# A change to a kernel

A Trainium2 kernel in Tile. Each change is traced through the code before it is run; then its result is given, and at the end why.

## The inputs

From the reference program:

~~~python
D_MODEL = 1024
BATCH = 1
SEQ = 2048
DEPTH = 1
DEC_BATCH = 8
DEC_SEQ = 1
PAST_LEN = 16384
PAGE_SIZE = 128
D_MIX = D_MODEL
C_CONV = D_MIX // 2
CONV_WIDTH = 31
DN_HEADS = 4
DN_DK = (D_MIX - C_CONV) // DN_HEADS
DN_DV = DN_DK
DN_QK = DN_HEADS * DN_DK
DN_V = DN_HEADS * DN_DV
QKV_COLS = 2 * DN_QK + DN_V
SHORT_CONV = 4
DN_CHUNK = 64
N_MEM = 256
MEM_HEADS = 4
MEM_HD = D_MODEL // MEM_HEADS
D_FF = -(-8 * D_MODEL // (3 * 256)) * 256
O_GLU_A = 0
O_GLU_B = C_CONV
O_QKV = 2 * C_CONV
O_Z = O_QKV + QKV_COLS
O_BETA = O_Z + DN_V
O_DECAY = O_BETA + DN_HEADS
IN_COLS = O_DECAY + DN_HEADS
kernel_name = 'hymba_conformer_gdn_memxattn_step'
~~~

The reference program's inputs, by name, type and shape:

~~~text
x_prompt: float32 [1, 2048, 1024]
x_sample: float32 [8, 1, 1024]
mem_prompt: float32 [1, 256, 1024]
cache_conv: float32 [1, 8, 30, 512]
state_short_conv: float32 [1, 8, 3, 1536]
state_delta: float32 [1, 8, 4, 128, 128]
cache_mem_k: float32 [1, 8, 256, 4, 256]
cache_mem_v: float32 [1, 8, 256, 4, 256]
norm_mix: float32 [1, 1024]
w_in: float32 [1, 1024, 3080]
conv_w: float32 [1, 31, 512]
conv_b: float32 [1, 512]
conv_ln_g: float32 [1, 512]
conv_ln_b: float32 [1, 512]
sc_w: float32 [1, 4, 1536]
a_log: float32 [1, 4]
dt_bias: float32 [1, 4]
dn_norm: float32 [1, 128]
w_out: float32 [1, 1024, 1024]
norm_mem_q: float32 [1, 1024]
norm_mem_kv: float32 [1, 1024]
w_mq: float32 [1, 1024, 1024]
w_mk: float32 [1, 1024, 1024]
w_mv: float32 [1, 1024, 1024]
w_mo: float32 [1, 1024, 1024]
norm_ffn: float32 [1, 1024]
w_gate: float32 [1, 1024, 2816]
w_up: float32 [1, 1024, 2816]
w_down: float32 [1, 2816, 1024]
norm_f: float32 [1024]
~~~

## The kernel

This version passes the check below. Parts that the changes do not touch are left out, as marked.

~~~python
from contextlib import ExitStack
import concourse.bass as bass
import concourse.tile as tile
from concourse import mybir
from concourse.masks import make_identity
from concourse._compat import with_exitstack
F32 = mybir.dt.float32
F32R = mybir.dt.float32r
AF = mybir.ActivationFunctionType
ALU = mybir.AluOpType
AX = mybir.AxisListType
P = 128
# ... lines 13 to 15 left out
TB = 512
# ... lines 17 to 26 left out
MH = 4
MD = 256
DFF = 2816
NF = DFF // P
# ... lines 31 to 33 left out
HALO = 32
SLACK = 2000.0
VEC = (
    ("norm_mix", KC), ("norm_mem_q", KC), ("norm_mem_kv", KC), ("norm_ffn", KC), ("conv_b", 4), ("conv_ln_g", 4),
    ("conv_ln_b", 4), ("dn_norm", 1), ("norm_f", KC),
)
PAIRS = [(b, b + 1) for b in range(0, NB, 2)]
NG = NF // 2
NW = 6
NT2 = 28
NACT = 22
DEC_A = 1
DEC_Q = (0, 13)
DEC_O = (1, 12)
# ... lines 48 to 53 stand in the diff
NPA = 5
DSL = 1000.0
NSL = 300.0
NRAW = 11
class Clock:
    def __init__(self):
        self.at = {"pe": 0.0, "act": 0.0, "dve": 0.0, "pool": 0.0, "sp": 0.0, "dma": 0.0}
        self.ready, self.used = {}, {}
        self.table = None
        self.ring, self.nbank = {}, {"mm": 3, "s": 3, "o": 1, "cv": 1}
        self.held = set()
    def when(self, aps):
        return max([self.ready.get(a.name, 0.0) for a in aps], default=0.0)
    def bank_free(self, tag):
        names, n = self.ring.get(tag, []), self.nbank[tag]
# ... lines 69 to 71 left out
        return self.used[last] + 60 if last in self.used and last not in self.held else float("inf")
    def run(self, eng, ns, ins, out, lat=70.0):
        t = max(self.at[eng], self.when(ins), self.ready.get("free " + out.name, 0.0))
        self.at[eng] = t + ns
        for a in ins:
            self.used[a.name] = max(self.used.get(a.name, 0.0), t + ns)
        self.ready[out.name] = max(self.ready.get(out.name, 0.0), t + ns + lat)
# ... lines 79 to 85 left out
class Engine:
    def __init__(self, real, name, clock):
        self.real, self.name, self.clock = real, name, clock
    def __getattr__(self, op):
        f = getattr(self.real, op)
        def call(**kw):
# ... lines 92 to 94 left out
            src = kw.get("in_", kw.get("in0"))
            n = max(elems(out), elems(src)) if src is not None else elems(out)
            if self.name == "act":
                ns = 80 + 0.86 * n + 93 * (len(ins) - 1) + (60 if kw.get("accum_out") is not None else 0)
                t = SETS.get(kw.get("func"))
# ... lines 100 to 102 left out
            elif self.name == "dve":
                fast = op in ("tensor_copy", "tensor_scalar") and src.space != bass.MemoryType.PSUM
                ptr = any(hasattr(kw.get(k), "shape") for k in ("scalar", "scalar1"))
                ns = (125 if ptr else 65) + n * (6.2 if op == "reciprocal" else 0.53 if fast else 1.05)
            else:
                ns = 300 + n * 165 if kw.get("op") == ALU.pow else 120 + n * (2.2 if op == "tensor_tensor" else 3.4)
            self.clock.run(self.name, ns, ins, out)
            if kw.get("accum_out") is not None:
                self.clock.ready[kw["accum_out"].name] = self.clock.ready[out.name]
            return r
        return call
class Sched:
# ... lines 115 to 121 left out
    def vt(self):
        return self.clock.at["pe"]
    def add(self, gen, slack=-20.0, first=False):
        lane = [gen, self.vt, gen.__name__, slack]
        self.lanes.insert(0 if first else len(self.lanes), lane)
        return lane
    def due(self, w, slack):
        if isinstance(w, tuple):
            kind, n = w
            if kind == "dve":
                return self.clock.at["dve"] <= self.vt + n
            if kind == "ps":
                return self.clock.bank_free(n) <= self.vt + 20
            return self.room[kind]() >= n
        if isinstance(w, list):
            return self.clock.when(w) + slack <= self.vt
        if callable(w):
            return w()
        return w <= self.vt
    def tick(self):
# ... lines 142 to 144 left out
        for lane in list(self.lanes):
            while lane[0] is not None and self.due(lane[1], lane[3]):
                try:
                    w = next(lane[0])
                    if isinstance(w, (int, float)):
                        w = self.vt + max(w, 1.0)
                    elif not (isinstance(w, (tuple, list)) or callable(w)):
# ... lines 152 to 159 left out
    def wait(self, until):
        while self.vt < until:
# ... lines 162 to 164 left out
            if self.vt < until:
                d = min(100.0, until - self.vt)
                self.clock.at["pe"] += d
    def until(self, cond, why):
        t0 = self.vt
        while not cond():
            assert not self.busy
            self.hook()
            self.tick()
            if not cond():
                self.clock.at["pe"] += 50.0
                if self.vt > t0 + 2e6:
                    raise RuntimeError(why)
    def finish(self, *lanes):
        for lane in lanes:
            self.until(lambda: lane[0] is None, "finish " + lane[2])
# ... lines 181 to 186 left out
def hybrid_step(ctx: ExitStack, tc: tile.TileContext, i: dict, o: list):
    nc = tc.nc
    C = Clock()
    V, A, G = Engine(nc.vector, "dve", C), Engine(nc.scalar, "act", C), Engine(nc.gpsimd, "pool", C)
    GS = nc.gpsimd
    S = Sched(C)
    def dma(out, in_, after=0.0):
        nc.sync.dma_start(out=out, in_=in_)
        n = 4
        for x in out.shape:
            n *= x
        C.at["sp"] = max(C.at["sp"] + 60, C.when([in_]), after)
        C.at["dma"] = max(C.at["dma"], C.at["sp"] + 1100) + max(n / 360.0, 60.0)
        C.ready[out.name] = max(C.ready.get(out.name, 0.0), C.at["dma"] + 1650)
        C.used[in_.name] = max(C.used.get(in_.name, 0.0), C.at["dma"])
    def mm(out, lhsT, rhs, start, stop, skip=False):
        n = elems(rhs)
        four = lhsT.dtype == F32 or n < 256
        S.wait(max(C.when([lhsT, rhs]), C.ready.get("free " + out.name, 0.0) if start else 0.0))
        nc.tensor.matmul(out, lhsT, rhs, start=start, stop=stop, skip_group_check=skip)
        C.run("pe", 3 + max(n, 64) * (4 if four else 1) / 2.4, [lhsT, rhs], out, 90.0)
    def transpose(out, in_, identity):
        S.wait(max(C.when([in_]), C.ready.get("free " + out.name, 0.0)))
        nc.tensor.transpose(out, in_, identity)
        C.run("pe", 110.0, [in_], out, 90.0)
    cst = ctx.enter_context(tc.tile_pool(name="cst", bufs=1))
    sm = ctx.enter_context(tc.tile_pool(name="sm", bufs=2))
    wpool = ctx.enter_context(tc.tile_pool(name="wpool", bufs=NW))
    rpool = ctx.enter_context(tc.tile_pool(name="rpool", bufs=NRAW))
# ... lines 216 to 219 left out
    dram = ctx.enter_context(tc.tile_pool(name="dram", bufs=1, space=bass.MemoryType.DRAM))
    W2 = 520
    uid = [0]
    def nm(s):
        uid[0] += 1
        return f"{s}_{uid[0]}"
    live = {"t2": set(), "act": set()}
    S.room = {"t2": lambda: NT2 - len(live["t2"]), "act": lambda: NACT - len(live["act"])}
    def t2(name, shape=(P, TB), dt=F32):
        n = 1
        for x in shape[1:]:
            n *= x
        t = t2pool.tile([P, W2], dt, tag="t2", name=nm(name))
        live["t2"].add(t.name)
        assert len(live["t2"]) <= NT2, sorted(live["t2"])
        v = t[: shape[0], :n]
        if len(shape) == 3:
            v = v.rearrange("p (a b) -> p a b", a=shape[1])
        return v
# ... lines 239 to 243 left out
    def drop(*tiles):
        for t in tiles:
            kind = "t2" if t.name in live["t2"] else "act"
            live[kind].remove(t.name)
    def need(kind, n):
        S.until(lambda: S.room[kind]() >= n, "need " + kind)
    def ps(name, tag="s", shape=(P, TB)):
# ... lines 251 to 253 left out
        t = psum.tile([P, 512], F32, tag=tag, name=nm(name), bufs=C.nbank[tag])
        v = t[: shape[0], :n]
        at = C.bank_free(tag)
        C.ready["free " + v.name] = 0.0 if at == float("inf") else at
        C.ring.setdefault(tag, []).append(v.name)
        if len(shape) == 3:
            v = v.rearrange("p (a b) -> p a b", a=shape[1])
        elif len(shape) == 4:
            v = v.rearrange("p (a b c) -> p a b c", a=shape[1], b=shape[2])
        return v
    def small(name, shape, tag=None, bufs=None, dt=F32):
        return sm.tile(list(shape), dt, tag=tag or name, name=nm(name), bufs=bufs)
    def const(name, shape, dt=F32):
        return cst.tile(list(shape), dt, tag=name, name=name)
# ... lines 268 to 270 left out
    x_first = [t2("xf") for _ in range(KC)]
# ... lines 272 to 275 left out
    for name, n_ in VEC:
        vcol_at[name] = rows
        rows += n_
    vcol_t = const("vcol", [P, rows])
    load_first((0,))
    dma(vcol_t, i["vec"])
    ones = const("ones", [P, P])
    GS.memset(ones, 1.0)
    ident = const("ident", [P, P])
    make_identity(nc, ident)
    ex = const("ex", [P, 13])
    GS.memset(ex[:, 0:4], 0.5)
    GS.memset(ex[:, 4:8], -1.0)
    GS.memset(ex[:, 8:13], -0.5)
    nhalf = ex[:, 8:12]
    def vcol(name, k):
        return vcol_t[:, vcol_at[name] + k : vcol_at[name] + k + 1]
    def vcols(name, n):
# ... lines 294 to 312 stand in the diff
    plan = Plan()
    def cols(w, c0):
        for half in range(2):
            plan.append((w, "c", c0, half))
    def rows_(w, r0s, c0, wd=TB):
        for r in r0s:
            plan.append((w, "r", r, c0))
    CAT = [4, 5, 6, 7, 0, 1, 2, 3]
    STEPS = ("h0", "h1", "h2", "z0", "h3", "z1", "g0", "g1", "z2", "g2", "g3", "z3")
    for pair in PAIRS:
        for st in STEPS:
            k = int(st[1])
            if st[0] == "h":
                at = [O_QKV // P + g + k for g in (H, 0, 2 * H)]
                if k == 0:
                    for half in range(2):
                        plan.extend(("w_in", "c", c0, half) for c0 in at)
# ... lines 330 to 332 left out
            elif st[0] == "z":
# ... lines 334 to 346 left out
    def square_plan(w, order, dec):
        if dec:
            for half in range(2):
                for m in range(2):
                    plan.append((w, "q", m, tuple(order[4 * half : 4 * half + 4])))
        else:
            rows_(w, order, 0)
        for m in range(2 if dec else 4, KC):
            for half in range(2):
                plan.append((w, "q", m, tuple(order[4 * half : 4 * half + 4])))
    def ffn_steps(b):
        steps = [("Q1", 0)]
        hold = HOLD if b == NB - 2 else 0
        for f in range(NF):
            if f and not early:
                steps.append(("Q1", f))
            g = NG - 2 if f == NF - 1 else f // 2 - 1 if f % 2 == 0 and 0 < f < NF - 2 else None
            if g is not None and g >= NG - hold:
                g = None
            dec = [w for w, (db, f0) in (("w_mq", DEC_Q), ("w_mo", DEC_O)) if db == b and f0 <= f < f0 + KC]
            steps += [("P5", f), ("P6", f)]
            steps += [("dec", dec[0], 2 * (f - (DEC_Q if dec[0] == "w_mq" else DEC_O)[1]) + n) for n in range(2) if dec]
            steps += [("Q2", f), ("Q3", f), ("Q7", f)]
            early = g is None and f + 1 < NF
            if early:
                steps.append(("Q1", f + 1))
            if g is not None:
                steps.append(("down", g, 0))
            steps.append(("P4", f))
            if g is not None:
                steps += [("down", g, j) for j in range(1, KC // 2)]
        if not hold and b != NB - 1:
            steps += [("down", NG - 1, j) for j in range(KC // 2)]
        return steps
    PROD = {"P5": 0, "P6": 1, "Q3": 2, "Q7": 3}
    def ffn_key(st, f):
        if st in PROD:
            return ("sums", "c", f, PROD[st])
# ... lines 385 to 412 stand in the diff
        for hp in range(2):
            rows_("wk", range(KC), hp * TB)
        square_plan("vp", list(range(KC)), False)
    out_plan(0)
    att_plan(0)
    out_plan(1)
    for b in range(NB):
        ffn_plan(b)
        if b + 1 < NB:
            att_plan(b + 1)
        if b + 2 < NB:
            out_plan(b + 2)
        elif b + 1 < NB:
            plan.extend(("w_down", "d", g, j) for g in range(NG - HOLD, NG) for j in range(KC // 2))
    plan.extend(("w_down", "d", NG - 1, j) for j in range(KC // 2))
    wsrc = dict(i)
# ... lines 429 to 505 stand in the diff
            self.pump()
# ... lines 507 to 513 stand in the diff
                self.split()
# ... lines 515 to 520 stand in the diff
    ws = WS()
    S.hook = ws.pump
    def tick():
        ws.pump()
        S.tick()
    def get_cols(w, c0):
        return [ws.get(w, "c", c0, half) for half in range(2)]
    def wk(wt, part, kc):
        return wt[kc // 4][:, part, (kc % 4) * P : (kc % 4 + 1) * P]
    def split_ps(src, dst_hi, dst_lo, scale=None):
        if scale is None:
            A.activation(out=dst_hi, in_=src, func=AF.Copy)
            V.tensor_tensor(out=dst_lo, in0=src, in1=dst_hi.bitcast(F32), op=ALU.subtract)
        else:
            A.activation(out=dst_hi, in_=src, func=AF.Copy, scale=scale)
            V.scalar_tensor_tensor(out=dst_lo, in0=src, scalar=scale, in1=dst_hi.bitcast(F32), op0=ALU.mult, op1=ALU.subtract)
# ... lines 537 to 542 left out
    def pm(name, shape=(P, TB), more=()):
        tags = ["mm", *more]
        if not any(c[0] is not None for c in convs):
            tags.append("cv")
        if not any(c[0] is not None for c in chains):
            tags.append("o")
        free_at = lambda: min(C.bank_free(t) for t in tags)
        if free_at() == float("inf"):
            S.until(lambda: free_at() < float("inf"), "bank")
        free = {t: max(C.bank_free(t), S.vt) for t in tags}
        return ps(name, min(tags, key=lambda t: free[t]), shape)
    def gemm_cols(name, wt, src, dec=False, ks=range(KC), free=2, first=0):
        spans = spans_of(dec) if dec else [(0, TB)]
        more = ["s"] if dec and ("late" not in src or "rsb" in src) else []
        pts = [pm(name, (P, hi - lo), more) for lo, hi in spans]
        for n_, k in enumerate(ks):
            if k not in src:
                S.until(lambda: k in src, "operand " + name)
            three(pts, wk(wt, 0, first + n_), wk(wt, 1, first + n_), src[k], spans, n_ == 0, n_ == len(ks) - 1)
# ... lines 562 to 564 left out
    def three(pts, wh, wl, x, spans, first, last, skip=False):
        for w_, part in ((wh, 0), (wh, 1), (wl, 0)):
            for pt, (lo, hi) in zip(pts, spans):
                mm(pt, w_, x[:, part, lo:hi], first and w_ is wh and part == 0, last and w_ is wl, skip)
    def square(x, n=TB):
        j = t2("sqj")[:, :n]
        A.activation(out=j, in_=x, func=AF.Square, scale=1.0 / 32.0)
        return j
    def rstd(sqs, n):
# ... lines 574 to 577 left out
        for t in range(nt):
            for k, s_ in enumerate(sqs):
# ... lines 580 to 584 left out
        G.tensor_tensor(out=r, in0=m, in1=ex[:, 8 : 8 + nt], op=ALU.pow)
        yield r
        return r
    def spread(r, n, both=False, spare=RES):
# ... lines 589 to 598 left out
        A.activation(out=rb_, in_=pb, func=AF.Copy)
# ... lines 600 to 603 left out
    def norm_raw(xs, gain, res, keep, split=True, rows_too=False, adder=None, spare=RES):
        acc = None
        for k, (ok, x) in enumerate(xs):
# ... lines 607 to 609 left out
            if split:
                yield ("act", 1)
                a = act("hT")
                split_ps(x, a[:, 0, :TB], a[:, 1, :TB], scale=None if gain is None else vcol(gain, k))
# ... lines 614 to 618 left out
            if acc is None:
                acc = j
            else:
                (adder or (G if k < KC - 1 else V)).tensor_tensor(out=acc, in0=acc, in1=j, op=ALU.add)
# ... lines 623 to 627 left out
    def norm_in(b, res, go=1):
# ... lines 629 to 631 left out
        for k in range(KC):
            while len(xs) < min(k + 4, KC):
                yield ("t2", 1 + RES)
# ... lines 635 to 642 left out
            yield ("t2", 1 + RES)
            j = square(x)
            drop(x)
            if acc is None:
                acc = j
            else:
                G.tensor_tensor(out=acc, in0=acc, in1=j, op=ALU.add)
# ... lines 650 to 653 left out
    def norm_mem(res):
        acc = None
        for j in range(KC // 2):
            yield ("t2", 2 + RES)
# ... lines 658 to 667 left out
            if acc is None:
                acc = sq
            else:
                G.tensor_tensor(out=acc, in0=acc, in1=sq, op=ALU.add)
                drop(sq)
        res["rs"] = yield from rstd([acc[:, c * NM : (c + 1) * NM] for c in range(2)], NM)
    def tiny_bcast_rsqrt(sq, n, groups, scale, eps, name):
        yield ("ps", "s")
        pc = ps(name + "c", shape=(P, 1))
        for g, s_ in enumerate(sq):
# ... lines 678 to 681 left out
        G.tensor_tensor(out=r[:n, :], in0=m[:n, :], in1=ex[:n, 8:9], op=ALU.pow)
# ... lines 683 to 697 left out
    def ride1(h, a):
        hi, lo = a[:, 0, TB : TB + DEC], a[:, 1, TB : TB + DEC]
        V.tensor_copy(out=hi, in_=h)
        V.tensor_tensor(out=lo, in0=h, in1=hi.bitcast(F32), op=ALU.subtract)
# ... lines 702 to 704 left out
    def dec_split(h, hd):
        n = h.shape[1]
        V.tensor_copy(out=hd[:, :n, 0:DEC], in_=h)
        V.tensor_tensor(out=hd[:, :n, DEC:16], in0=h, in1=hd[:, :n, 0:DEC].bitcast(F32), op=ALU.subtract)
# ... lines 709 to 727 left out
    def softplus_g(x, shape, out):
        n = shape
        def s_(name):
            return small("sp" + name, n)
# ... lines 732 to 734 left out
        A.activation(out=e, in_=nx, func=AF.Exp)
# ... lines 736 to 740 left out
        s2 = s_("s2")
# ... lines 742 to 754 left out
    def dec_mixer():
        yield ("t2", 1 + RES)
        tmp = t2("dtmp", (P, 64, DEC))
        def part(lo, n):
            return tmp[:, lo : lo + n, :]
        u = small("ud", [P, 4, DEC], bufs=1)
        A.activation(out=u, in_=pdec[:, 4:8, :], func=AF.Sigmoid)
# ... lines 762 to 764 left out
        A.activation(out=eb[:, 4:8], in_=bdd[:, 0:4], func=AF.Sigmoid)
# ... lines 766 to 788 left out
        t_ = small("cd2", [P, 4, DEC], bufs=1)
# ... lines 790 to 806 left out
        A.activation(out=c, in_=c, func=AF.Silu)
# ... lines 808 to 821 left out
        A.activation(out=qkv, in_=qkv, func=AF.Silu)
        zd = small("zd", [P, 4, DEC], bufs=1)
        A.activation(out=zd, in_=pdec[:, 20:24, :], func=AF.Silu)
# ... lines 825 to 835 left out
        A.activation(out=eb[:, 0:4], in_=eb[:, 0:4], func=AF.Exp)
# ... lines 837 to 861 left out
        vt = t2("vt", (16, TB), dt=F32R)
# ... lines 863 to 921 left out
        A.activation(out=bds, in_=pb_, func=AF.Copy)
# ... lines 923 to 925 left out
        A.activation(out=beta, in_=bd2[:, :, 0:4], func=AF.Sigmoid)
# ... lines 927 to 942 left out
        A.activation(out=neg, in_=gcol, func=AF.Exp)
        V.tensor_scalar(out=neg, in0=neg, scalar1=-1.0, scalar2=None, op0=ALU.mult)
        egl = small("egl", [P, NT, H], bufs=NB)
        A.activation(out=egl, in_=gl, func=AF.Exp)
        egt = small("egt", [P, NT, H], bufs=NB)
        A.activation(out=egt, in_=pg[:, 1, :].rearrange("p (t h) -> p t h", h=H), func=AF.Exp)
# ... lines 949 to 957 left out
        res.update(beta=beta, g=g, gcol=gcol, neg=neg, egl=egl, egt=egt)
# ... lines 959 to 965 left out
        A.activation(out=acc, in_=um_[:, 0:TB], func=AF.Identity, scale=cw[:, ct, 0:1], bias=vcol("conv_b", ct))
# ... lines 967 to 974 left out
        A.activation(out=res, in_=acc, func=AF.Copy)
# ... lines 976 to 978 left out
    def conv_block(b):
# ... lines 980 to 983 left out
        for t in range(NT):
            sl = slice(b * TB + t * P, b * TB + (t + 1) * P)
# ... lines 986 to 1021 left out
        for pt, lo, hi in pts:
# ... lines 1023 to 1025 left out
    def short_conv(pts, hT, ch, b):
        need("t2", 2)
        raw = t2("raw", (P, TB + 3))
        acc = t2("acc")
        evac(raw[:, 3:], pts, hT)
        A.activation(out=acc, in_=raw[:, 3:], func=AF.Copy, scale=scw[:, ch, 3:4])
        G.tensor_copy(out=raw[:, 0:3], in_=halo[:, ch, :])
        G.tensor_copy(out=halo[:, ch, :], in_=raw[:, TB : TB + 3])
# ... lines 1034 to 1084 left out
    def dn_front(h, b, sc, prev, out):
# ... lines 1086 to 1093 left out
        for t_, g in ((kT, H), (qT, 0), (vT, 2 * H)):
# ... lines 1095 to 1131 left out
        G.tensor_tensor(out=s12, in0=s12, in1=ex[:, 0:12], op=ALU.pow)
        brk = small("brk", [P, NT], bufs=NFR)
        G.tensor_tensor(out=brk, in0=s12[:, 4:8], in1=beta, op=ALU.mult)
        A.activation(out=du, in_=du, func=AF.Exp)
        qg = rb.rearrange("p a b -> p (a b)")
        A.activation(out=qg, in_=qg, func=AF.Exp)
        yield [vT, s12, qg]
        G.tensor_tensor(out=qg, in0=qg, in1=qT, op=ALU.mult)
# ... lines 1140 to 1181 left out
        yield lambda: prev is None or "done" in prev
        yield [Tm, lt, W]
        u1 = u1s[0]
        def left(x, s):
            return x.rearrange("p c (b e s) -> p c b e s", e=2, s=s)[:, :, :, 0, :]
        for s in LEV:
# ... lines 1188 to 1192 left out
            V.tensor_tensor(out=left(u1, s), in0=left(pu, s), in1=msk, op=ALU.mult)
            yield u1
            yield ("ps", "s")
            pu = ps("pu2", shape=(P, NT, P))
            if s == LEV[-1]:
                for c in range(NT):
                    mm(pu[0:64, c, 64:P], u1[:, c, 0:64], W[:, c, 64:P], True, True)
                V.tensor_copy(out=W[0:64, :, 64:P], in_=pu[0:64, :, 64:P])
                break
            for c in range(NT):
                mm(pu[:, c, :], W[:, c, :], u1[:, c, :], True, True)
            V.tensor_tensor(out=left(Tm, s), in0=left(pu, s), in1=left(Tm, s), op=ALU.add)
# ... lines 1205 to 1211 left out
            A.activation(out=W, in_=pt, func=AF.Copy)
            yield W
        drop(lt, Tm)
        out.update(kd=kd, vn=vn, W=W, at=at, qg=qg, kT=kT, s12=s12, brk=brk, held=held, done=True)
    def dn_chain(h, b, f, sc, prev, out):
        yield lambda: "done" in f and (prev is None or "done" in prev)
        yield lambda: (h, b) in zdone
        neg, egt = sc["neg"][:, :, h], sc["egt"][:, :, h]
        kT, kd, vn, W, at, qg, s12, brk = (f[k] for k in ("kT", "kd", "vn", "W", "at", "qg", "s12", "brk"))
        yield ("ps", "o")
        po = ps("po", tag="o", shape=(P, NT, DK))
        C.held.add(po.name)
# ... lines 1224 to 1241 left out
            Sn = sm.tile([P, DK], F32, tag=f"S{h}", name=nm("S"), bufs=2)
# ... lines 1243 to 1252 left out
        fronts.pop()
        osc = t2("osc", (P, NT, DK))
        cq = small("cq", [P, NT])
        G.tensor_scalar(out=cq, in0=s12[:, 8:12], scalar1=float(DK) ** -0.5, scalar2=None, op0=ALU.mult)
        fc = small("fc", [P, NT])
        G.tensor_tensor(out=fc, in0=cq, in1=cq, op=ALU.mult)
        G.tensor_tensor(out=fc, in0=fc, in1=m4, op=ALU.mult)
        G.tensor_scalar(out=fc, in0=fc, scalar1=1.0 / DK, scalar2=1e-6, op0=ALU.mult, op1=ALU.add)
        G.tensor_tensor(out=fc, in0=fc, in1=nhalf, op=ALU.pow)
        G.tensor_tensor(out=fc, in0=fc, in1=cq, op=ALU.mult)
        yield fc
        V.tensor_tensor(out=osc, in0=po, in1=bc(fc, 2, [P, NT, DK]), op=ALU.mult)
        C.held.remove(po.name)
        out["done"] = True
        yield ("t2", 1 + RES)
# ... lines 1268 to 1282 left out
    def mem_t(kv, hf, mt, res):
# ... lines 1284 to 1294 left out
        for hh in range(2):
            a = res[2 * hf + hh]
            hi, lo = (a[:, l, :TB].rearrange("p (c m) -> p c m", c=2)[:, :, mt * P : (mt + 1) * P] for l in range(2))
            split_ps(pt[:, 2 * hh : 2 * hh + 2, :], hi, lo)
        res["n"] = res.get("n", 0) + 1
    kv_done, act_keep, fronts = [], [0], []
    xt_ = {}
    def load_x(b, cat=None):
        xs = []
        yield lambda: cat is None or len(cat) == KC
        for k in range(KC):
            yield ("t2", 1 + RES)
# ... lines 1307 to 1309 left out
    def cat_prep(b, res):
        order = [4, 5, 6, 7, 0, 1, 2, 3]
        for kc in order:
# ... lines 1313 to 1322 left out
            A.activation(out=a[:, 0, :TB], in_=c, func=AF.Copy)
            V.tensor_tensor(out=a[:, 1, :TB], in0=c, in1=a[:, 0, :TB].bitcast(F32), op=ALU.subtract)
            drop(c)
            if b == 0:
                yield lambda: ldm[0] is None
# ... lines 1328 to 1330 left out
    S.add(norm_raw([(0, lambda k=k: x_first[k]) for k in range(KC)], "norm_mix", hT, False, rows_too=True, adder=V), 300.0)
    ws.limit = 3
    ws.pump()
    load_first((1, 2, 3))
    ws.limit = 6
    ws.pump()
    load_first((4, 5, 6, 7))
    ws.limit = len(plan.raws)
# ... lines 1339 to 1363 left out
    A.activation(out=nea, in_=nea, func=AF.Exp)
    V.tensor_scalar(out=nea, in0=nea, scalar1=-1.0, scalar2=None, op0=ALU.mult)
    wbd = const("wbd", [P, KC, 16], F32R)
    A.activation(out=wbd[:, :, 0:8], in_=wraw, func=AF.Copy)
    V.tensor_tensor(out=wbd[:, :, 8:16], in0=wraw, in1=wbd[:, :, 0:8].bitcast(F32), op=ALU.subtract)
    drop(wraw)
    halo = const("halo", [P, 12, 3])
    GS.memset(halo, 0.0)
    Sst = {}
    for h in range(H):
        Sst[h] = sm.tile([P, DK], F32, tag=f"S{h}", name=nm("S"), bufs=2)
        GS.memset(Sst[h], 0.0)
    uT = [dram.tile([P, HALO + SEQ], F32, tag=f"uT{k}", name=f"uT{k}") for k in range(4)]
    cvT = dram.tile([4, P, SEQ], F32, tag="cvT", name="cvT")
    catc = dram.tile([4, P, SEQ], F32, tag="catc", name="catc")
    catT = [catc[k] for k in range(4)] + [dram.tile([P, SEQ], F32, tag=f"catT{k}", name=f"catT{k}") for k in range(4, 8)]
    qkvd = {(ch, b): dram.tile([P, TB], F32, tag=f"q{ch}_{b}", name=f"q{ch}_{b}") for ch in range(12) for b in range(NB)}
# ... lines 1381 to 1387 stand in the diff
    zl = [dram.tile([32, 2064], F32, tag=f"zl{k}", name=f"zl{k}") for k in range(NZ)]
    zw = [dram.tile([32, 2064], F32, tag=f"zw{k}", name=f"zw{k}") for k in range(NZ)]
    zt_ = [dram.tile([32, 2064], F32, tag=f"zt{k}", name=f"zt{k}") for k in range(NZ)]
    qdd = dram.tile([DEC, D], F32, tag="qdd", name="qdd")
    zt = t2("zt", (P, 516))
    GS.memset(zt, 0.0)
    for k in range(4):
        dma(uT[k][:, 0:HALO], zt[:, 0:HALO])
    for k in range(NZ):
        for z in (zw[k], zt_[k]):
            dma(z.rearrange("a b -> (a b)").rearrange("(p x) -> p x", p=P), zt)
    drop(zt)
    u1s = [const("u1", [P, NT, P])]
# ... lines 1401 to 1404 left out
    def before(d, b, h):
        return d.get((b - 1, h) if b % 2 else (b + 1, h - 1) if h else (b - 1, H - 1))
    def first_items(items, hT):
        pts = [ps("hd", tag="mm") for _ in items]
        wts = [[], [], []]
        for half in range(2):
            for n_, (_, c0, _) in enumerate(items):
                wts[n_].append(ws.get("w_in", "c", c0, half))
            for kc in range(4 * half, 4 * half + 4):
                S.until(lambda: kc in hT, "first norm")
                for n_, pt in enumerate(pts):
                    three([pt], wk(wts[n_], 0, kc), wk(wts[n_], 1, kc), hT[kc], [(0, TB)], kc == 0, kc == KC - 1)
                    tick()
        for pt, (_, _, then) in zip(pts, items):
# ... lines 1419 to 1438 left out
    def glub_then(k):
        def then(b, pts, dp):
# ... lines 1441 to 1444 left out
            evac(sg, pts, hTs[b], AF.Sigmoid)
            G.tensor_tensor(out=sg, in0=sg, in1=hTs[b]["rsb"], op=ALU.mult)
        return then
    def glua_then(k):
        def then(b, pts, dp):
            if b == DEC_A:
                V.tensor_copy(out=pdec[:, k, :], in_=dp)
            sg = sgs_.pop(b)
            for pt, lo, hi in pts:
                V.tensor_tensor(out=sg[:, lo:hi], in0=pt, in1=sg[:, lo:hi], op=ALU.mult)
            dma(uT[k][:, HALO + b * TB : HALO + (b + 1) * TB], sg)
            udone.add((k, b))
            if b == NB - 1:
                S.add(conv_tail(k, sg))
# ... lines 1459 to 1464 stand in the diff
        if pair[0] == 0:
            hTs[1] = {"late": True}
            S.add(norm_in(1, hTs[1], lambda: KC - 1 in hT), NSL, True)
        for st in STEPS:
            if st == STEPS[-KA]:
                act_keep[0] = NACT
            if st == STEPS[1]:
                act_keep[0] = 0
            if st == STEPS[-NAHEAD] and pair != PAIRS[-1]:
                nxt = (pair[0] + 2, pair[1] + 2)
                hTs.update((b, {"late": True}) for b in nxt)
                S.add(chain_of(*[norm_in(b, hTs[b]) for b in nxt]), NSL, True)
            k = int(st[1])
            if st[0] == "h":
                items = [("hd", O_QKV // P + g + k, q_then(g + k)) for g in (H, 0, 2 * H)]
            elif st[0] == "z":
# ... lines 1481 to 1483 left out
            if st == "h0":
                if pair[0] == 0:
                    wts = first_items(items, hT)
                else:
                    wts = [[], [], []]
                    for half in range(2):
                        for n_, (_, c0, _) in enumerate(items):
                            wts[n_].append(ws.get("w_in", "c", c0, half))
                for b in pair[pair[0] == 0 :]:
                    if b == DEC_A:
                        S.until(lambda: hdn_ready and KC - 1 in hTs[b], "decode norm")
                        dec_ride(hdn, hTs[b])
                    for wt, (name, c0, then) in zip(wts, items):
                        then(b, *gemm_cols(name, wt, hTs[b], b == DEC_A, free=2 if b == pair[1] else 0))
                for b in pair:
                    S.add(scalars(b, hTs[b], scs_[b]), SLACK)
                    convs.append(S.add(conv_block(b), SLACK))
            elif st == STEPS[-2]:
                late = [(get_cols("w_in", it[1]), it) for it in items]
            elif st == STEPS[-1]:
# ... lines 1504 to 1513 left out
            if st[0] == "h":
                for b in pair:
                    S.add(dn_front(k, b, scs_[b], before(fr_, b, k), fr_[b, k]), SLACK)
                    chains.append(S.add(dn_chain(k, b, fr_[b, k], scs_[b], before(ch_, b, k), ch_[b, k]), SLACK))
            if st == "g0" and pair == PAIRS[-1]:
                mT = {}
                S.add(norm_mem(mT), NSL, True)
        if DEC_A in pair:
            ldm = S.add(dec_mixer(), SLACK)
        for b in pair:
            S.until(lambda: "beta" in scs_[b], "scalars")
# ... lines 1525 to 1529 left out
    S.until(lambda: KC - 1 in mT, "mem norm")
    kvT = [{}, {}]
    for wi, w in enumerate(("w_mk", "w_mv")):
        for hf in range(2):
            pts = [ps("mkv", tag="mm") for mt in range(2)]
            for kc in range(KC):
                wt = ws.get(w, "r", kc, hf * TB)
# ... lines 1537 to 1543 left out
            for mt in range(2):
                need("t2", 2)
                kv = t2("kv")
                S.until(lambda: "rs" in mT, "mem norm")
                A.activation(out=kv, in_=pts[mt], func=AF.Copy, scale=mT["rs"][:, mt : mt + 1])
                dst = o[5 + wi][0, 0].rearrange("m h e -> m (h e)")
                dma(dst[mt * P : (mt + 1) * P, hf * TB : (hf + 1) * TB], kv)
                S.add(mem_t(kv, hf, mt, kvT[wi]), SLACK)
    drop(*[mT["tile", j] for j in range(KC // 2)])
    ws.pool_lo = None
    def joined(dst, rows, c0, pt, scale=None):
        need("t2", 1)
        y = t2("jn")
        if scale is None:
            A.activation(out=y, in_=pt, func=AF.Copy)
        else:
            A.activation(out=y, in_=pt, func=AF.Copy, scale=scale)
        dma(dst[0, rows * P : (rows + 1) * P, c0 : c0 + TB], y)
        drop(y)
    S.until(lambda: kvT[0].get("n") == 4, "keys")
    for dh in range(2):
        for hp in range(2):
            wts = [ws.get("w_mqT", "r", e, dh * TB) for e in range(4 * hp, 4 * hp + 4)]
            for k in range(4):
# ... lines 1568 to 1574 left out
                joined(wsrc["wk"], 4 * dh + k, hp * TB, pt, vcol("norm_mem_q", 4 * dh + k))
            ws.free(4)
    drop(*[kvT[0][h] for h in range(MH)])
    S.until(lambda: kvT[1].get("n") == 4, "values")
    for h in range(MH):
        for dh in range(2):
            wts = [ws.get("w_mo", "r", 2 * h + c, dh * TB) for c in range(2)]
            for mc in range(2):
# ... lines 1583 to 1590 left out
                joined(wsrc["vp"], 2 * h + mc, dh * TB, pt)
# ... lines 1592 to 1594 left out
    def add_x(xs, m, pts, dp):
        for pt, lo, hi in pts:
            V.tensor_tensor(out=xs[m][:, lo:hi], in0=pt, in1=xs[m][:, lo:hi], op=ALU.add)
        if dp is not None:
            V.tensor_tensor(out=xd[:, m, :], in0=dp, in1=xd[:, m, :], op=ALU.add)
    def square_gemm(w, src, order, xs, done, dec, apart):
# ... lines 1601 to 1603 left out
        def others():
            own = all(kc in src for kc in order) and xs()
            return (["s"] if own else []) + (["cv", "o"] if own or apart() else [])
        for m in range(n0):
            if m == n0 - 1:
                S.until(lambda: any(C.bank_free(t) < 1e12 for t in ("mm", *others())), "fourth bank")
            pts.append([pm("rg", (P, hi - lo), others() if len(spans) * m + k > 2 else []) for k, (lo, hi) in enumerate(spans)])
        for n_, kc in enumerate(order):
            if not dec:
                wt = ws.get(w, "r", kc, 0)
            elif n_ % 4 == 0:
                wts = [ws.get(w, "q", m, tuple(order[n_ : n_ + 4])) for m in range(n0)]
            S.until(lambda: kc in src, "operand " + w)
            for m in range(n0):
                t_, at = (wts[m], n_ % 4) if dec else (wt, m)
                wh, wl = t_[:, 0, at * P : (at + 1) * P], t_[:, 1, at * P : (at + 1) * P]
                three(pts[m], wh, wl, src[kc], spans, n_ == 0, n_ == KC - 1)
                if n_ == KC - 1:
                    S.until(lambda: xs(), "x")
                    add_x(xs(), m, *parts(pts[m], dec))
                    done.add(m)
# ... lines 1625 to 1627 left out
            elif n_ % 4 == 3:
                ws.free(n0)
        for m in range(n0, KC):
            wt = [ws.get(w, "q", m, tuple(order[4 * half : 4 * half + 4])) for half in range(2)]
            add_x(xs(), m, *gemm_cols("rg", wt, src, dec, order))
            done.add(m)
        drop(*[src[kc] for kc in order])
# ... lines 1635 to 1637 left out
    def dec_row(w, n, hd, then, at=[]):
        hf, kc = n // KC, n % KC
        if kc == 0:
            S.until(lambda: not any(c[0] is not None for c in convs) and C.bank_free("cv") < 1e12, "bank")
            at[:] = [ps("dr", "cv", (16, TB))]
        wt = ws.get(w, "r", kc, hf * TB)
# ... lines 1644 to 1647 left out
        if kc == KC - 1:
            need("t2", 1)
            r = t2("dr", (16, TB))
            A.activation(out=r, in_=at[0], func=AF.Copy)
# ... lines 1652 to 1671 left out
    def dec_attend():
# ... lines 1673 to 1676 left out
        for b in range(DEC):
            for hf in range(2):
                yield ("t2", 3 + RES)
# ... lines 1680 to 1704 left out
        A.activation(out=pe, in_=psc, func=AF.Exp, scale=1.0 / 16.0, bias=mx, accum_out=sd)
# ... lines 1706 to 1714 left out
        for mc in range(2):
            GS.memset(pbs[mc].bitcast(F32), 0.0)
            src = pp[:, mc, :].rearrange("p (b h) -> p b h", h=MH)
            for l in range(2):
                first = pbs[mc][:, 0:504].rearrange("p (b x) -> p b x", x=72)
                last = pbs[mc][:, 504:512].unsqueeze(1)
                for v, sv in ((first, src[:, 0:7, :]), (last, src[:, 7:8, :])):
                    hi = v[:, :, 0:MH]
# ... lines 1723 to 1727 left out
        for hf in range(2):
            yield ("ps", "o")
            po = ps("podd", tag="o", shape=(64, TB))
            for b in range(DEC):
                for mc in range(2):
                    yield ("t2", 3 + RES)
                    vt, vh, vl = t2("vtd"), t2("vth", dt=F32R), t2("vtl", dt=F32R)
# ... lines 1735 to 1790 left out
    def norm_res(xs, done, gain, res, rows_too, split=True):
# ... lines 1792 to 1904 left out
    def ffn_norm(b, done, op):
# ... lines 1906 to 1910 left out
        def parts_of(a, src, lo=None):
            hi, lo = a[:, 0, : src.shape[1]], a[:, 1, : src.shape[1]]
            A.activation(out=hi, in_=src, func=AF.Copy)
            V.tensor_tensor(out=lo, in0=src, in1=hi.bitcast(F32), op=ALU.subtract)
        for k in range(4):
# ... lines 1916 to 1927 left out
            ts = [t2("tt", (P, 520)) for _ in range(2)]
# ... lines 1929 to 1936 left out
            for name, src in (("x0", x0a), ("x1", x1[:, : 2 * w]), ("t12", ts[0][:, : 2 * w]), ("t34", ts[1][:, : 2 * w])):
# ... lines 1938 to 1940 left out
                    op["tiles"].append(a)
                if name == "x0":
# ... lines 1943 to 1947 left out
                    hi, lo = (a[:, l, at : at + w] for l in range(2))
# ... lines 1949 to 1958 left out
    def ffn(b, op, go_on):
# ... lines 1960 to 2009 left out
                    drop(*op["tiles"])
# ... lines 2011 to 2018 left out
        def add_half(m, pts):
            for n_, pt in enumerate(pts):
                lo, hi = n_ * TB // 2, (n_ + 1) * TB // 2
# ... lines 2022 to 2098 left out
    ops = {b: {"tiles": []} for b in range(NB)}
# ... lines 2100 to 2102 left out
    def output(b):
        done = set()
# ... lines 2105 to 2117 left out
        ws.pool_lo, ws.ahead = "near", 8
        rest = ffn(b, ops[b], go[b])
        ws.pool_lo, ws.ahead = False, 4
# ... lines 2121 to 2181 left out
~~~

## The check

Each version is built for the chip and then run in the instruction-level simulator with its race detector on. The run must end, and the outputs must be finite and agree with the reference within bounds. A version can fail by a data race, a semaphore race, a deadlock, NaN or inf, wrong values, a read of memory that it has not written, or a refusal by the build. The simulator fills memory that was never written with NaN and refuses most reads of bytes that still belong to an earlier tile. Tile gives a tile its slot at its first write; tiles of one tag take their slots in the order in which the code first writes them, while other ready work may be reordered; a deadlock over slots is found when the kernel is built.

## Change 1, to the kernel above

~~~diff
--- before.py
+++ after.py
@@ -48,6 +48,7 @@
 DEC_F = 2
 HOLD = 3
 RES = 5
+SUMS_AT, SUMS_GAP = 40000.0, 10000.0
 NAHEAD = 3
 NFR = 3
 KA = 5
@@ -294,19 +295,12 @@
         return vcol_t[:, vcol_at[name] : vcol_at[name] + n]
     class Plan(list):
         def __init__(self):
-            self.raws, self.raw_of, self.uses = [], [], []
-        def raw(self, *what):
-            self.raws.append(what)
-            self.uses.append(0)
-            if what[0] == "sum":
-                for k in what[1:3]:
-                    self.uses[k] += 1
-            return len(self.raws) - 1
-        def append(self, key, raw=None):
+            self.raws, self.raw_of = [], []
+        def append(self, key):
             super().append(key)
-            raw = self.raw("dma", *key) if raw is None else raw
-            self.raw_of.append(raw)
-            self.uses[raw] += 1
+            self.raw_of.append(len(self.raws))
+            if key[0] != "sums":
+                self.raws.append(key)
         def extend(self, keys):
             for key in keys:
                 self.append(key)
@@ -385,28 +379,13 @@
         w, half = {"Q1": ("w_gate", 0), "Q2": ("w_gate", 1), "P4": ("w_up", 1)}[st]
         return (w, "c", f, half)
     def ffn_plan(b):
-        at = {}
         for st, f, *j in ffn_steps(b):
             if st == "down":
                 plan.append(("w_down", "d", f, j[0]))
             elif st == "dec":
                 plan.append((f, "r", j[0] % KC, j[0] // KC * TB))
-            elif b:
+            else:
                 plan.append(ffn_key(st, f))
-            else:
-                if st == "Q1":
-                    plan.append(ffn_key(st, f))
-                    at["Q1", f] = plan.raw_of[-1]
-                    continue
-                if st == "P5":
-                    u1, u0 = (plan.raw("dma", "w_up", "c", f, half) for half in (1, 0))
-                    g0, g1 = at["Q1", f], plan.raw("dma", "w_gate", "c", f, 1)
-                    s1 = plan.raw("sum", u0, u1, f, 0)
-                    s2 = plan.raw("sum", s1, g0, f, 1)
-                    at = {**at, "Q2": g1, "P4": u1, "P5": s1, "P6": s2}
-                    at["Q3"] = plan.raw("sum", g1, s2, f, 2)
-                    at["Q7"] = plan.raw("sum", g0, u0, f, 3)
-                plan.append(ffn_key(st, f), at[st])
     def out_plan(b):
         square_plan("w_out", CAT, b == 0)
     def att_plan(b):
@@ -429,77 +408,66 @@
     class WS:
         def __init__(self):
             self.ld = self.sp = self.gt = self.fr = 0
-            self.raw, self.done, self.tiles = {}, {}, {}
+            self.raw, self.done, self.tiles, self.ends = {}, {}, {}, {}
+            self.cut = 0
             self.limit = len(plan.raws)
-            self.left = list(plan.uses)
             self.pool_lo = True
             self.ahead = 4
         def may_load(self, far=None):
             j = self.ld
-            if j >= self.limit or (j >= NRAW and self.left[j - NRAW]):
+            if j >= self.limit or j >= self.cut + NRAW:
                 return False
-            if far is None:
-                if self.sp < len(plan) and j >= plan.raw_of[self.sp] + self.ahead:
-                    return False
-                return plan.raws[j][0] == "dma" or C.when([self.raw[k] for k in plan.raws[j][1:3]]) <= S.vt
-            return True
-        def used(self, k):
-            self.left[k] -= 1
-            self.done[k] = max(self.done.get(k, 0.0), C.used[self.raw[k].name])
-            if not self.left[k]:
-                del self.raw[k]
+            return far is not None or self.sp >= len(plan) or j < plan.raw_of[self.sp] + self.ahead
         def engine(self, pool_ns=1300.0):
             return G if C.at["pool"] < S.vt + pool_ns else V
         def load(self):
             j = self.ld
-            how, *what = plan.raws[j]
+            w, kind, a, b_ = plan.raws[j]
             r = rpool.tile([P, TB], F32, tag="raw", name=nm("raw"))
             fr = self.done.get(j - NRAW, 0.0)
-            if how == "sum":
-                x, y, f, k = what
-                self.engine(2600.0).tensor_tensor(out=r, in0=self.raw[x], in1=self.raw[y], op=ALU.add)
-                dma(wsrc["sums"][f, k], r)
-                self.used(x)
-                self.used(y)
+            src = wsrc[w]
+            if kind in "cd":
+                dma(r, src[a, b_], fr)
+            elif kind == "q":
+                k0 = b_[0]
+                src = src[0, k0 * P : (k0 + 4) * P, a * P : (a + 1) * P].rearrange("(k p) c -> p k c", p=P)
+                dma(r.rearrange("p (k c) -> p k c", k=4), src, fr)
             else:
-                w, kind, a, b_ = what
-                src = wsrc[w]
-                if kind in "cd":
-                    dma(r, src[a, b_], fr)
-                elif kind == "q":
-                    k0 = b_[0]
-                    src = src[0, k0 * P : (k0 + 4) * P, a * P : (a + 1) * P].rearrange("(k p) c -> p k c", p=P)
-                    dma(r.rearrange("p (k c) -> p k c", k=4), src, fr)
-                else:
-                    dma(r, src[0, a * P : (a + 1) * P, b_ : b_ + TB], fr)
+                dma(r, src[0, a * P : (a + 1) * P, b_ : b_ + TB], fr)
             self.raw[j] = r
             self.ld += 1
         def split(self):
             j = self.sp
-            k = plan.raw_of[j]
-            r = self.raw[k]
             t = wpool.tile([P, 2, TB], F32R, tag="w", name=nm("w"))
-            A.activation(out=t[:, 0, :], in_=r, func=AF.Copy)
+            self.tiles[j] = t
+            self.sp += 1
+            if plan[j][0] == "sums":
+                _, _, f, k = plan[j]
+                dma(t.bitcast(F32), wsrc["sums"][f, k], self.ends.get(j - NW, 0.0))
+                return
+            r = self.raw.pop(plan.raw_of[j])
             if self.pool_lo == "near":
                 eng = self.engine()
             elif self.pool_lo is None:
                 eng = G if max(C.at["pool"], S.vt) + 600 < max(C.at["dve"], S.vt) else V
             else:
                 eng = G if (self.pool_lo or any(c[0] is not None for c in convs)) and j > 9 else V
+            A.activation(out=t[:, 0, :], in_=r, func=AF.Copy)
             eng.tensor_tensor(out=t[:, 1, :], in0=r, in1=t[:, 0, :].bitcast(F32), op=ALU.subtract)
-            self.tiles[j] = t
-            self.sp += 1
-            self.used(k)
+            self.done[plan.raw_of[j]] = C.used[r.name]
+            self.cut += 1
         def pump(self):
             while self.may_load():
                 self.load()
-            while (
-                self.sp < len(plan) and plan.raw_of[self.sp] < self.ld and self.sp < self.fr + NW
-                and C.when([self.raw[plan.raw_of[self.sp]]]) <= S.vt
-            ):
+            while self.sp < len(plan) and self.sp < self.fr + NW and self.ready():
                 self.split()
                 while self.may_load():
                     self.load()
+        def ready(self):
+            if plan[self.sp][0] == "sums":
+                return True
+            k = plan.raw_of[self.sp]
+            return k < self.ld and C.when([self.raw[k]]) <= S.vt
         def get(self, *key):
             j = self.gt
             assert plan[j] == key, (plan[j], key)
@@ -507,7 +475,7 @@
             if self.sp <= j and self.sp >= self.fr + NW:
                 S.until(lambda: self.sp < self.fr + NW, "weight slots")
             while self.sp <= j:
-                while self.ld <= plan.raw_of[self.sp]:
+                while plan[self.sp][0] != "sums" and self.ld <= plan.raw_of[self.sp]:
                     assert self.may_load(True), "raw slots"
                     self.load()
                 assert self.sp < self.fr + NW, "weight slots"
@@ -515,6 +483,7 @@
             self.gt += 1
             return self.tiles.pop(j)
         def free(self, n):
+            self.ends.update((self.fr + k, S.vt) for k in range(n))
             self.fr += n
             self.pump()
     convs, chains = [], []
@@ -1381,7 +1350,7 @@
     zd = {(h, b): dram.tile([P, TB], F32, tag=f"z{h}_{b}", name=f"z{h}_{b}") for h in range(H) for b in range(NB)}
     udone, cat_done, sdone, zdone = set(), set(), set(), set()
     wsrc["wk"] = dram.tile([1, D, D], F32, tag="wk", name="wk")
-    wsrc["sums"] = dram.tile([NF, 4, P, TB], F32, tag="sums", name="sums")
+    wsrc["sums"] = dram.tile([NF, 4, P, 2, TB], F32, tag="sums", name="sums")
     wsrc["vp"] = dram.tile([1, D, D], F32, tag="vp", name="vp")
     gcd = [dram.tile([NT, H, P], F32, tag=f"gcd{k}", name=f"gcd{k}") for k in range(NB)]
     NZ = 3
@@ -1459,6 +1428,29 @@
             else:
                 drop(sg)
         return then
+    def sums():
+        yield SUMS_AT
+        for f in range(NF):
+            yield ("t2", 6 + RES)
+            u1, u0, g0, g1 = ts = [t2("sw") for _ in range(4)]
+            for t_, (w, half) in zip(ts, (("w_up", 1), ("w_up", 0), ("w_gate", 0), ("w_gate", 1))):
+                dma(t_, i[w][f, half])
+            for k, out, x, y in ((0, u1, u0, u1), (3, u0, g0, u0), (1, g0, u1, g0), (2, g1, g1, g0)):
+                yield [x, y]
+                G.tensor_tensor(out=out, in0=x, in1=y, op=ALU.add)
+                yield ("t2", 2 + RES)
+                hi, lo = (t2(n_, dt=F32R) for n_ in ("sh", "sl"))
+                yield out
+                A.activation(out=hi, in_=out, func=AF.Copy)
+                yield hi
+                G.tensor_tensor(out=lo, in0=out, in1=hi.bitcast(F32), op=ALU.subtract)
+                yield lo
+                for l, part in enumerate((hi, lo)):
+                    dma(wsrc["sums"][f, k][:, l], part.bitcast(F32))
+                drop(hi, lo)
+            drop(*ts)
+            yield SUMS_GAP
+    S.add(sums(), SLACK)
     hTs = {0: hT}
     scs_ = {b: {} for b in range(NB)}
     for pair in PAIRS:
~~~

### Trace

1. The diff, hunk by hunk.
 - Constants `SUMS_AT, SUMS_GAP` are added.
 - `Plan` loses its use counts. A key "sums" gets no raw entry, and every other key gets one.
 - `ffn_plan`: block 0 now reads "sums" from DRAM as the later blocks do.
 - `WS`: the raw ring is bounded by `cut`, the "sum" loads go, and a "sums" entry is DMAed straight into a `w` tile (F32R, [P, 2, TB]).
 - `ready`, `get` and `free` are adapted, and `ends` holds clock times.
 - The DRAM tile `sums` becomes [22, 4, 128, 2, 512].
 - A new lane `sums()` uses `t2` slots, Pool, ACT and the sync queue.

2. Plan indexing. For a normal key, `self.raw_of.append(len(self.raws))` precedes `self.raws.append(key)`, so entry and raw agree. For keys c0, c1, sums, c2, `raw_of` is 0, 1, 2, 2. The sums entry names the next raw, but `split` returns before `self.raw.pop`, so it consumes nothing. `load` unpacks `w, kind, a, b_`, and the printed keys all have four parts. This closes.

3. Raw ring. Could raw j take a slot whose old reader is not yet emitted? `may_load` refuses `j >= self.cut + NRAW`, with NRAW = 11. At cut = 0, at most raws 0 to 10 load. Raw 11 needs cut = 1, which is set after both reads of raw 0 (the ACT copy and the subtraction) are emitted. Non-sums splits consume raws in order, so cut = 500 means raws 0 to 499 are done. In `get`, a load is forced only while `ld <= raw_of[sp]`, which equals cut, so the ring condition holds. The early limits 3 and 6 are as before.

4. Weight slots. The sums tile is first written by `dma(t.bitcast(F32), ...)`. Splits run only while `self.sp < self.fr + NW`, so with NW = 6 the seventh tile waits until `free` has counted the first. Its matmuls are then already in the code. The sync queue may wait on that slot, but only on work emitted earlier, so no printed line forms a cycle.

5. Arithmetic. Old: s1 = u0+u1 (k 0), s2 = s1+g0 (k 1), g1+s2 (k 2), g0+u0 (k 3). New, in place:
 - (0, u1, u0, u1) makes u1 = s1.
 - (3, u0, g0, u0) makes u0 = g0+u0 while g0 is still raw.
 - (1, g0, u1, g0) makes g0 = s2.
 - (2, g1, g1, g0) makes g1 = g1+s2.
 `PROD` maps P5, P6, Q3, Q7 to 0, 1, 2, 3. The order 0, 3, 1, 2 matters, and it is the right one. Loads `i[w][f, half]` match kind "c", `src[a, b_]`.

6. Operands and dtypes. `hi` is F32R written by an ACT Copy, and `lo` is F32R written by a Pool subtraction from SBUF; both forms already stand in `split`. No PSUM operand reaches Pool. Each part is stored as `part.bitcast(F32)` into `[f, k][:, l]`, [128, 512], and the read of `[f, k]`, [128, 2, 512], fills `t.bitcast(F32)` in the same layout: part 0 high, part 1 low. The Trainium skill says a cast during a DMA must be issued from GpSimd, and that a float32r destination always casts. Both sync DMAs are F32 to F32, so the bitcasts remove the cast. The DMA carries the already rounded bits unchanged.

7. `t2` accounting. At most 4 + 2 tiles are live in this lane. It asks for 11 free before the first four and 7 free before each hi/lo pair. `drop(hi, lo)` follows both DMAs, and `drop(*ts)` follows the last use. `hi` and `lo` are created before their first write, but the slot is given at the write, and live tiles never exceed 28 by the assertion. Room can only be waited for. The lane keeps four slots while it waits for 7, which narrows the other lanes; their full demands stand partly in left-out lines.

8. Ordering of DRAM data. Does every write of `sums[f, k]` come in the code before its read? If it does, Tile orders the read behind the DMA writes. The Trainium skill warns that DMAs are ordered only by completion semaphores, and Tile generates those. But `ready` returns True for "sums" with no test that lane `sums()` has reached f, and no `finish` of the lane is printed. A late lane would mean an unwritten read. The order thus rests on the deterministic build-time clock.

9. Lane pace by that clock. It starts at 40 us. Per f:
 - The loads cost about 5 us, plus the 2 us of SLACK.
 - Each k costs about 1.25 (Pool) + 2 + 0.5 (ACT) + 2 + 1.25 + 2, near 9 us, so four are about 37 us.
 - The gap is 10 us.
 That makes about 54 us, and 22 trips end near 1230 us if no room or Pool wait intervenes. f = 0 is stored near 85 us and f = 10 near 630 us.

10. Consumer pace. The mixer's column products alone are 24 columns x 4 blocks x 24 matmuls x 0.216 us, about 500 us.
 - The delta-rule fronts and chains use F32 products at about 216 ns each, several tens per head and block, so perhaps 300 to 400 us over 16.
 - Memory keys and values, the `wk` and `vp` products, `out_plan(0)`, `att_plan(0)` and `out_plan(1)` add roughly 200 to 250 us.
 So f = 0 is wanted near 1000 to 1200 us, and each further f about 14 us later or more, putting f = 21 near 1300 to 1500 us. At f = 10 the lane is some 500 us ahead. At f = 21 the margin is perhaps 100 to 250 us. Prefetch shortens it by at most six entries, under one f.

11. Could starvation eat that margin? The lane is added before the fronts, so each tick offers it freed slots ahead of later-added lanes, apart from those added with `first=True`. The fronts keep many `t2` tiles, and `live <= 17` is required for a new f. The lines that show their occupancy are partly left out, so this stays a possibility and not a finding.

12. Weighing. Index, ring, slot, arithmetic and dtype checks all close. The riskiest access is the DMA from `wsrc["sums"][f, k]` into a weight tile. It is closed only by timing: `S.add(sums(), SLACK)` at the mixer's start and about 1.2 ms of lane work against an FFN that begins about then and consumes later. If it fails, the first fault is a read of `sums` before its write. The forecast is a pass with moderate confidence.

Verdict before the run: it passes the check (chance of passing: 62 in 100).

### Result

The version produced NaN or inf.

~~~text
NonfiniteError: sums_244 has 131072 nan elements, 100%
~~~

## Trying a fix

Step 8 found this fault. The message's 131072 elements in `sums_244` equal 128 x 2 x 512, one block `[f, k]`, wholly NaN: the `ready` line `return True` admits it unwritten. Reads need lane progress, and the lane enough `t2` room to progress while a read waits.

~~~diff
--- before.py
+++ after.py
@@ -411,4 +411,5 @@
             self.raw, self.done, self.tiles, self.ends = {}, {}, {}, {}
             self.cut = 0
+            self.summed, self.short = set(), False
             self.limit = len(plan.raws)
             self.pool_lo = True
@@ -466,5 +467,5 @@
         def ready(self):
             if plan[self.sp][0] == "sums":
-                return True
+                return plan[self.sp][2] in self.summed
             k = plan.raw_of[self.sp]
             return k < self.ld and C.when([self.raw[k]]) <= S.vt
@@ -475,4 +476,8 @@
             if self.sp <= j and self.sp >= self.fr + NW:
                 S.until(lambda: self.sp < self.fr + NW, "weight slots")
+            if plan[j][0] == "sums":
+                self.short = True
+                S.until(lambda: self.sp > j or self.ready(), "sums")
+                self.short = False
             while self.sp <= j:
                 while plan[self.sp][0] != "sums" and self.ld <= plan.raw_of[self.sp]:
@@ -1432,22 +1437,24 @@
         yield SUMS_AT
         for f in range(NF):
-            yield ("t2", 6 + RES)
-            u1, u0, g0, g1 = ts = [t2("sw") for _ in range(4)]
-            for t_, (w, half) in zip(ts, (("w_up", 1), ("w_up", 0), ("w_gate", 0), ("w_gate", 1))):
-                dma(t_, i[w][f, half])
-            for k, out, x, y in ((0, u1, u0, u1), (3, u0, g0, u0), (1, g0, u1, g0), (2, g1, g1, g0)):
+            yield lambda: S.room["t2"]() >= (4 if ws.short else 4 + RES)
+            x, y = (t2("sw") for _ in range(2))
+            hi, lo = (t2(n_, dt=F32R) for n_ in ("sh", "sl"))
+            for k, loads in (
+                (3, ((x, "w_gate", 0), (y, "w_up", 0))), (0, ((x, "w_up", 1), (y, "w_up", 0))),
+                (1, ((y, "w_gate", 0),)), (2, ((y, "w_gate", 1),)),
+            ):
+                for t_, w, half in loads:
+                    dma(t_, i[w][f, half])
                 yield [x, y]
-                G.tensor_tensor(out=out, in0=x, in1=y, op=ALU.add)
-                yield ("t2", 2 + RES)
-                hi, lo = (t2(n_, dt=F32R) for n_ in ("sh", "sl"))
-                yield out
-                A.activation(out=hi, in_=out, func=AF.Copy)
+                G.tensor_tensor(out=x, in0=x, in1=y, op=ALU.add)
+                yield x
+                A.activation(out=hi, in_=x, func=AF.Copy)
                 yield hi
-                G.tensor_tensor(out=lo, in0=out, in1=hi.bitcast(F32), op=ALU.subtract)
+                G.tensor_tensor(out=lo, in0=x, in1=hi.bitcast(F32), op=ALU.subtract)
                 yield lo
                 for l, part in enumerate((hi, lo)):
                     dma(wsrc["sums"][f, k][:, l], part.bitcast(F32))
-                drop(hi, lo)
-            drop(*ts)
+            ws.summed.add(f)
+            drop(x, y, hi, lo)
             yield SUMS_GAP
     S.add(sums(), SLACK)
~~~

Both `pump` and `get` now admit a sums entry only after all four blocks of its `f` are stored in code order, so Tile can order the read. The lane holds four `t2` tiles in place of six and asks for no more room midway; it may enter the reserve only while `get` waits. The main risk is fewer than four free tiles during such a wait, or an allocation count in left-out lines. A pass is somewhat more likely than not. Chance of passing: 62 in 100.

The patched version passed the check.

The run confirms that the gate and the reworked lane pass together; the patched version was not run on a chip. It cures the fault: `ready` and `get` now put the stores of an `f` ahead of its reads in the code. That the lane lacked `t2` room is likely only, and the four-tile hunk, not tested alone, is not proven. It gives up the four loads issued together and reads `w_gate` half 0 and `w_up` half 0 twice.

## Why change 1 failed

The rule comes from the code and the message: Tile orders a DRAM read behind a write only if the write stands earlier in the code, so the code must ensure, by a fixed order of issue or by a test before the read, that the write has been issued. A clock estimate does not supply that order.

Before the change, `load` made each sum in plan order and block 0 used it from its raw tile. The later blocks read the DRAM copy further on in the plan, so the reads could not come first.

A chip would be harmed: the matmuls would use whatever that DRAM held (not run).

The trace in hindsight. Step 8 saw the hole: "`ready` returns True for "sums" with no test that lane `sums()` has reached f". Steps 9 to 12 then let an estimate close it. Step 9 added its total "if no room or Pool wait intervenes", though the lane has five room waits per `f`. Step 10 guessed the FFN's start and its 14 us per `f`. Step 11 rightly left starvation open, since the lines that show the `t2` occupancy are partly left out, but step 12 still forecast a pass.

By the trace's own figures, the consumer's last `f` falls at about 1294 to 1494 us against a last store near 1218 us. That margin is 76 to 276 us, where step 10 gave 100 to 250.

The printed `yield ("t2", 6 + RES)` and `yield ("t2", 2 + RES)` allow at most 17 and 21 live tiles out of `NT2 = 28`. A long enough delay there uses up the margin, and no printed line would then hold the reader back. In the patched version a late lane makes `get` wait, and while it waits the lane may start an `f` with four free tiles.

To carry over. When a change moves the producer of a DRAM buffer into a separately scheduled lane, look for a condition that makes the reader's issue wait for the producer's store. An estimated lead in modelled time does not close the question.
